# A change to a kernel

A Trainium2 kernel in raw Bass. Each change is traced through the code before it is run; then its result is given, and at the end why.

## The inputs

From the reference program:

~~~python
D_MODEL = 1024
BATCH = 1
SEQ = 512
DEPTH = 2
N_HEADS = 16
N_KV_HEADS = 4
HEAD_DIM = 64
GROUP = N_HEADS // N_KV_HEADS
ATTN_WIDTH = N_HEADS * HEAD_DIM
KV_WIDTH = N_KV_HEADS * HEAD_DIM
WINDOW = 128
BLOCK = 128
ATTN_IN = 2 * ATTN_WIDTH + 2 * KV_WIDTH
POOL_WIDTH = D_MODEL
POOL_WINDOWS = (2, 4, 8, 16)
N_POOL_GROUPS = len(POOL_WINDOWS)
POOL_GC = POOL_WIDTH // N_POOL_GROUPS
POOL_IN = 2 * POOL_WIDTH
N_MIXERS = 2
N_A = (DEPTH + 1) // 2
N_B = DEPTH // 2
EPS = 1e-6
CHUNK = 64
Q_BLOCK = 128
ROPE_THETA = 10000.0
SB_HEAD_DIM = 64
SB_WIDTH = D_MODEL // 2
SB_HEADS = SB_WIDTH // SB_HEAD_DIM
DF_HEAD_DIM = 64
DF_WIDTH = D_MODEL - SB_WIDTH
DF_HEADS = DF_WIDTH // (2 * DF_HEAD_DIM)
MIX_WIDTH = SB_WIDTH + DF_WIDTH
PROJ_WIDTH = 3 * SB_WIDTH + 3 * DF_WIDTH
D_FF = 4 * D_MODEL
_drawn_inputs = setup_inputs
def setup_inputs(seed=0):
    out = dict(first_inputs(seed))
    for name, value in second_inputs(seed + 1).items():
        if name != "x":
            out[name + "_2"] = value
    return out
def setup_inputs(seed=0):
    import zlib
    import numpy as np
    out = dict(_drawn_inputs(seed))
    spreads = {}
    factors = {'attn_sinks': 8.0,
     'attn_norm_2': 4.056,
     'subln_norm_2': 7.766,
     'lam_q2_2': 8.0,
     'mlp_norm_2': 3.682,
     'final_norm_2': 2.845}
    for name, (base, spread) in spreads.items():
        noise = np.random.default_rng([zlib.crc32(name.encode()), seed]).standard_normal(out[name].shape)
        drawn = base * np.exp(spread * noise) if base else spread * noise
        out[name] = __import__('jax').numpy.asarray(drawn.astype(out[name].dtype))
    for name, factor in factors.items():
        out[name] = (out[name] * factor).astype(out[name].dtype)
    return out
~~~

## The kernel

This version passes the check below. Parts that the changes do not touch are left out, as marked.

~~~python
import math
from contextlib import ExitStack
import concourse.bass as bass
from concourse import mybir
F32 = mybir.dt.float32
F32R = mybir.dt.float32r
BF16 = mybir.dt.bfloat16
ALU = mybir.AluOpType
ACT = mybir.ActivationFunctionType
P = 128
EPS = 1e-6
NEG = -1e30
# ... lines 13 to 16 left out
        before = self.n.get(name, 0)
        self.n[name] = before + k
        return before
def make_plan(depth):
    tally = Tally()
# ... lines 22 to 34 left out
        elif k in ("sb_pv", "sb_o", "df_sq"):
# ... lines 36 to 39 left out
    plan = {}
# ... lines 41 to 58 left out
    for l in range(depth):
# ... lines 60 to 76 left out
        for d in range(4):
            first = 4 * (5 + 3 * d)
# ... lines 79 to 82 left out
            out_ = at(first + 14, op="df_pv", d=d)
            at(first + 14, op="df_sq", d=d, of=out_)
            at(first + 18, op="df_f", d=d)
        for p in range(4):
            first = 4 * (18 + 2 * p)
            for i, when in enumerate((0, 2, 5)):
                at(first + when, op="sb_qk", p=p, i=i, last=p == 3 and i == 2)
            for i in range(5):
                at(first + 6 + i, op="sb_t", p=p, i=i)
            out_ = at(first + 11, op="sb_pv", p=p, i=0)
            at(first + 12, op="sb_o", p=p, of=out_)
        order = ["df_f", "df_t", "sb_t", "df_qk", "sb_qk", "df_pv", "sb_pv", "df_sq", "sb_o"]
        for position, step in sorted(todo, key=lambda x: (x[0], order.index(x[1]["op"]))):
            step["part"] = position % 4
# ... lines 97 to 102 stand in the diff
    return plan
def build(nc, x, norm_g, attn_w_in, attn_sinks, attn_w_out, pool_w_in, pool_w_mix, pool_scale,
          pool_w_out, final_g, w_in_2, w_o_2, attn_norm_2, subln_norm_2, lam_q1_2, lam_k1_2,
          lam_q2_2, lam_k2_2, mlp_norm_2, w_ff1_2, w_ff2_2, final_norm_2, rope_table, out):
    S, D = x.shape[1], x.shape[2]
    KT = D // P
    NB = S // P
    DEPTH = w_in_2.shape[0]
    FF = w_ff1_2.shape[2]
    BLOCKS = FF // D
    plan = make_plan(DEPTH)
    LAST_T = plan["tiles"]
    NS = S + NB
# ... lines 116 to 118 left out
    CHUNKS = [(0, 512, [3]), (512, 512, [2, 0]), (1024, 256, [1])]
    ORD = {3: 0, 2: 1, 0: 2, 1: 3}
    POOL_LOW = {0: range(18, 26), 1: range(18, 26)}
    G_NORM, G_FINAL, G_SCALE, G_ATTN, G_MLP, G_LAST, G_SUB = 0, 16, 24, 32, 48, 64, 72
    GROWS = G_SUB + DEPTH
    G_MID = GROWS
    with ExitStack() as ctx:
        def sb(name, shape, dt=F32, c=ctx):
            return c.enter_context(nc.sbuf_tensor(name, shape, dt))
        def sem(name):
# ... lines 129 to 135 stand in the diff
        ident = sb("ident", [P, P])
        mean_w = sb("mean_w", [P, P])
        eps_w = sb("eps_w", [P, P])
        mask_df = sb("mask_df", [P, 512])
        inv_n = sb("inv_n", [P, PAD])
        grow = sb("grow", [GROWS, P])
        gain = sb("gain", [P, GROWS + KT])
        sink = sb("sink", [P, 16])
        lamw = sb("lamw", [P, 64])
        lamd = sb("lamd", [P, 2 * DEPTH])
        lame = sb("lame", [P, 2 * DEPTH])
        neglam = sb("neglam", [P, DEPTH])
        sq = sb("sq", [P, 2, S])
        acc = sb("acc", [P, S])
        rstd, res_rstd, nt = sb("rstd", [P, NS]), sb("res_rstd", [P, NS]), sb("nt", [P, NS])
        small = sb("small", [P, 64])
        tb = sb("tb", [P, 2, S])
        lamv = tb[:, 0, 0:4 * DEPTH * 64].rearrange("p (v n) -> p v n", v=4)
        U = ctx.enter_context(nc.psum_tensor("U", [P, 2, 512], F32))
        Z = ctx.enter_context(nc.psum_tensor("Z", [P, 2048], F32))
        T = ctx.enter_context(nc.psum_tensor("T", [P, 512], F32))
        O = ctx.enter_context(nc.psum_tensor("O", [P, 512], F32))
# ... lines 158 to 162 left out
        v0 = sb("v0", [P, NB, 256], c=a0)
# ... lines 164 to 166 left out
        a0.close()
        a1 = ExitStack()
        pad = sb("pad", [P, 6, PAD + S], c=a1)
        pf = sb("pf", [P, 2, S], c=a1)
        sz = sb("sz", [P, KT, S], c=a1)
# ... lines 172 to 188 stand in the diff
        cs_landed = sem("cs_landed")
        hi_done, lo_done, lo_pool_done = sem("hi_done"), sem("lo_done"), sem("lo_pool_done")
        psum_done, result_taken = sem("psum_done"), sem("result_taken")
        const_f, const_ready = sem("const_f"), sem("const_ready")
        mean_ready = sem("mean_ready")
        gain_done, gain_ready = sem("gain_done"), sem("gain_ready")
        lam_dot, lam_exp = sem("lam_dot"), sem("lam_exp")
        normed_hi_ready, normed_ready = sem("normed_hi_ready"), sem("normed_ready")
        second_hi_ready, second_ready = sem("second_hi_ready"), sem("second_ready")
        xt_ready = sem("xt_ready")
        first_landed, first_hi_done, first_lo_done, xt_copied = (sem(n) for n in ("first_landed", "first_hi_done", "first_lo_done", "xt_copied"))
        sq_ready, acc_done = sem("sq_ready"), sem("acc_done")
        rsqrt_ready, rstd_done = sem("rsqrt_ready"), sem("rstd_done")
        z_done, z_free = sem("z_done"), sem("z_free")
        p0_done, p0_free = sem("p0_done"), sem("p0_free")
        o_done, o_free = sem("o_done"), sem("o_free")
        negm_ready, exp_done, probs_ready = sem("negm_ready"), sem("exp_done"), sem("probs_ready")
        sigmoid_ready, zo_ready = sem("sigmoid_ready"), sem("zo_ready")
        product_ready, pair_ready = sem("product_ready"), sem("pair_ready")
        rope_shifted, rope_done = sem("rope_shifted"), sem("rope_done")
        df_weights_ready, sub_squares_ready = sem("df_weights_ready"), sem("sub_squares_ready")
        sub_ms_ready, sub_rsqrt_ready, df_out_ready = sem("sub_ms_ready"), sem("sub_rsqrt_ready"), sem("df_out_ready")
# ... lines 211 to 216 stand in the diff
        freed, wo_tiles = {}, set()
        for name, part in plan.items():
            if name in ("attn", "pool") or name[0] == "layer":
                for s in part:
                    freed[s["t"]] = s["r"] + s["n"] * (2 if s["kind"][-1] == "v" and s["t"] % 2 == 0 else 1)
                    if s["kind"] == "wo":
                        wo_tiles.add(s["t"])
            elif name[0] == "ff":
                for i in range(16 * BLOCKS):
# ... lines 226 to 230 left out
        MID = 2
# ... lines 232 to 235 left out
        for l in range(DEPTH):
            for w in plan["layer", l]:
                if w["kind"] in ("dfk", "dfq"):
                    rope_of[l, w["kind"], w["j"]] = rope_of_result[w["r"]] = len(rope_of) + 1
        def raw_view(t):
            k = 4 if t in wo_tiles else 8
            n = 4 * 256 // k
# ... lines 243 to 252 stand in the diff
            if n < 2:
                return Z[:, 1024 * head + c:1024 * head + c + w]
            return Z[:, 1024 * head + 512 + c:1024 * head + 512 + c + w]
        def swa_part(head, n):
# ... lines 257 to 259 left out
        pool_tiles = [plan["layer", l][at]["t"] + 2 for l in range(DEPTH) for at in POOL_LOW[l]]
        last_round, second_round = ({(l, st["p"]): st for l in range(DEPTH) for s in plan["layer", l] for st in s["steps"]
# ... lines 262 to 264 left out
        def scores(st, head, n):
            c0 = 1024 * (round_of(st) % 2) + 512 * head + (384 if n == 0 else 0)
            return Z[:, c0:c0 + P * (n + 1)]
        def round_scores(st):
            c0 = 1024 * (round_of(st) % 2)
            return Z[:, c0:c0 + 1024].rearrange("p (h n) -> p h n", h=2)[:, :, 0:CHUNKS[st["i"]][1]]
        def round_weights(st):
            c0, cn, _ = CHUNKS[st["i"]]
# ... lines 273 to 279 left out
        def lo_count(t):
            return t + 1 - sum(u <= t for u in pool_tiles)
        def wait_low(engine, t):
            if t in pool_tiles:
                engine.wait_ge(lo_pool_done, pool_tiles.index(t) + 1)
            else:
                engine.wait_ge(lo_done, lo_count(t))
# ... lines 287 to 290 left out
        def rows(w, c0, n=256):
            return w[:, c0:c0 + n].rearrange("(k p) n -> p k n", p=P)
        def pair_sources():
            w = attn_w_in[0]
            cols = [1024, 1280] + [256 * i for i in range(4)] + [1536 + 256 * i for i in range(4)]
            out_ = [rows(w, c) for c in cols]
# ... lines 297 to 324 left out
        def _(sp):
# ... lines 326 to 329 left out
            def load(p, src, phase, parity):
# ... lines 331 to 336 left out
                dst = raw[:, parity, :].rearrange("p (k n) -> p k n", k=k)
# ... lines 338 to 347 left out
            for l in range(DEPTH):
# ... lines 349 to 351 left out
                with sp.Fori(0, BLOCKS) as b:
                    for i in range(8):
                        if i < 4:
                            src = w_ff1_2[l][:, bass.ds(b * D + 256 * i, 256)].rearrange("(k p) n -> p k n", p=P)
                        else:
                            c = 256 * (i - 4)
                            src = w_ff2_2[l][bass.ds(b * D, D), c:c + 256].rearrange("(k p) n -> p k n", p=P)
# ... lines 359 to 366 left out
        def _(pool):
            g = nc.gpsimd
            def low_part(t):
# ... lines 370 to 372 left out
                src, shape = raw_view(t)
# ... lines 374 to 434 left out
        def _(act):
# ... lines 436 to 442 left out
            def conv(t, loop=None):
                if loop is None:
                    if t >= LAST_T:
                        return
                    act.wait_ge(raw_landed[t // 2 % 2], 16 * (t // 4 + 1))
                    if t >= 4:
                        act.wait_ge(psum_done, freed[t - 4])
                else:
                    act.wait_ge(raw_landed[t // 2 % 2], loop * 64 + 16 * (t // 4 + 1))
                    act.wait_ge(psum_done, loop * 16 + (loop_r[0] + t - 3))
                src, shape = raw_view(t)
                a.activation(w_slot(WH, t, shape), src, ACT.Copy).then_inc(hi_done, 1)
# ... lines 455 to 481 left out
            def prep(row, kt, r, dst=XH, mid=False):
                act.wait_ge(result_taken, r + 1)
                if row is not None:
                    a.activation(dst[:, kt, :], xT[:, kt, :], ACT.Copy, scale=gain[:, row + kt:row + kt + 1]).then_inc(normed_hi_ready, 1)
                for i in range(2 if mid else 1):
                    n = count["sq"]
                    if n >= 2:
                        act.wait_ge(acc_done, n - 1)
                    kw = dict(scale=gain[:, G_FINAL + kt:G_FINAL + kt + 1]) if i else {}
                    a.activation(sq[:, n % 2, :], xT[:, kt, :], ACT.Square, **kw).then_inc(sq_ready, 1)
                    count["sq"] += 1
# ... lines 493 to 686 left out
            for s in plan["pool"]:
# ... lines 688 to 698 left out
                if kind == "mix":
# ... lines 700 to 702 left out
                    for i in range(4):
                        act.wait_ge(result_taken, s["r"] + i + 1)
                        mh(tb[:, i % 2, :], 2 * i + j, XH)
                if kind == "out":
                    prep(G_MID, j, s["r"], dst=MH, mid=True)
            for l in range(DEPTH):
                for at, s in enumerate(plan["layer", l]):
                    t, j = s["t"], s["j"]
                    layer_slot(s, l, plan["layer", l][at - 1] if 1 <= at <= 17 else None)
                    if s["kind"] == "wo" and s["second"]:
                        for i in range(2):
                            prep(G_MLP + 8 * l, 2 * (j - 4) + i, s["r"] + i, dst=MH)
# ... lines 715 to 731 stand in the diff
                ff_block(BLOCKS - 1, last=True)
            stat(plan["last_stat"], S)
            act.wait_ge(rstd_done, 2)
            for m in range(1, 2 * NB, 2):
                n, c = m % NB, 512 * (m // NB)
                act.wait_ge(y_done, m + 1)
                a.activation(yrow[:, n, c:c + 512], y_bank(m), ACT.Copy, scale=rstd[:, S + n:S + n + 1]).then_inc(y_act, 1)
        @block.vector
        def _(dve):
# ... lines 741 to 747 left out
            def conv(t, loop=None):
                if loop is None:
                    if t >= LAST_T:
                        return
                    dve.wait_ge(raw_landed[t // 2 % 2], 16 * (t // 4 + 1))
                    dve.wait_ge(hi_done, t + 1)
                    if t >= 4:
                        dve.wait_ge(psum_done, freed[t - 4])
                else:
                    dve.wait_ge(raw_landed[t // 2 % 2], loop * 64 + 16 * (t // 4 + 1))
                    dve.wait_ge(hi_done, loop * 16 + (t + 1))
                    dve.wait_ge(psum_done, loop * 16 + (loop_r[0] + t - 3))
                src, shape = raw_view(t)
                v.tensor_tensor(w_slot(WL, t, shape), src, w_slot(WH, t, shape).bitcast(F32), ALU.subtract).then_inc(lo_done, 1)
            def prep_lo(row, kt, to=(XH, XL)):
                count["xh"] += 1
                dve.wait_ge(normed_hi_ready, count["xh"])
                v.scalar_tensor_tensor(out=to[1][:, kt, :], in0=xT[:, kt, :], scalar=gain[:, row + kt:row + kt + 1],
                                       in1=to[0][:, kt, :].bitcast(F32), op0=ALU.mult, op1=ALU.subtract).then_inc(normed_ready, 1)
            def stat(st, c0=0):
# ... lines 768 to 770 left out
                c1 = NS if st.get("columns") else S
                y, t = (res_rstd if st.get("res") else rstd)[:, c0:c1], nt[:, c0:c1]
                after(v.scalar_tensor_tensor(out=t, in0=y, scalar=-0.5, in1=y, op0=ALU.mult, op1=ALU.mult))
                v.tensor_tensor(t, t, Z[:, c0:c1], ALU.mult).then_inc(z_free, 1)
                dve.wait_ge(z_free, st["z"] + 1)
# ... lines 776 to 793 left out
            def swa_softmax_a(st):
# ... lines 795 to 798 left out
                for i in range(2):
                    h, b = 2 * j + i, 8 * i
                    for n in range(NB):
                        lo_, hi_ = swa_part(i, n)
# ... lines 803 to 809 left out
            def swa_softmax_b(st):
                j = st["pair"]
                for i in range(2):
# ... lines 813 to 816 left out
                    for n in range(NB):
                        lo_, hi_ = swa_part(i, n)
# ... lines 819 to 821 left out
            def swa_evict(st, i):
                c0, c1 = swa_round(i)
# ... lines 824 to 836 left out
            def df_max(st, l):
# ... lines 838 to 850 left out
                c0, c1 = ((0, 2), (2, 6), (6, 8))[i]
# ... lines 852 to 1046 left out
            def add_x(ps, kt, last, r):
                i = v.tensor_tensor(xT[:, kt, :], xT[:, kt, :], ps, ALU.add)
                i.then_inc(result_taken, 1)
                if last:
                    dve.wait_ge(result_taken, r + 1)
# ... lines 1052 to 1113 left out
            def pooled(j):
# ... lines 1115 to 1118 left out
                src, sh = 2 + j % 2, 2
                while sh < w:
                    dst = 5 if src == 4 else 4
                    after(v.tensor_tensor(pad[:, dst, PAD:], pad[:, src, PAD:], pad[:, src, PAD - sh:PAD + S - sh], ALU.add))
                    src, sh = dst, 2 * sh
# ... lines 1124 to 1130 left out
            for s in plan["pool"]:
# ... lines 1132 to 1143 left out
                ps = result(r)
# ... lines 1145 to 1149 left out
                elif kind == "mix":
                    for i in range(4):
                        if i:
                            ps = result(r + i)
# ... lines 1154 to 1168 left out
            def take(s, i, l):
# ... lines 1170 to 1173 left out
                ps = result(r + i)
                rb = rstd[:, 0:S]
                if kind in ("dfk", "dfq"):
# ... lines 1177 to 1180 left out
                    dve.wait_ge(result_taken, r + 1)
                    v.tensor_tensor(qk[kind][:, j, :], tb[:, 0, :], qk[kind][:, j, :], ALU.add).then_inc(rope_done, 1)
                elif kind == "sbk":
                    v.tensor_tensor(qk[kind][:, j, :], ps, rb, ALU.mult).then_inc(result_taken, 1)
                elif kind == "sbq":
                    v.scalar_tensor_tensor(out=qk[kind][:, j, :], in0=ps, scalar=0.125, in1=rb, op0=ALU.mult, op1=ALU.mult).then_inc(result_taken, 1)
                elif kind in ("dfv", "sbv"):
                    n = 2 * (j % 2) + i
                    c = 256 * (j // 2)
                    v.tensor_scalar(qk[kind][:, n, c:c + 256], ps[:, 0:256], rstd[:, S + n:S + n + 1], None, ALU.mult).then_inc(result_taken, 1)
                elif kind == "wo":
                    if l == 0 and j == 0 and i == 0:
                        dve.wait_ge(xt_ready, KT)
# ... lines 1194 to 1203 left out
            def finish(s, l):
# ... lines 1205 to 1208 left out
                for st in s["steps"]:
                    if st["op"] == "stat":
                        stat(st)
                        if not st.get("res"):
                            v.tensor_tensor(keys[:, 0, :], keys[:, 0, :], rstd[:, 0:S], ALU.mult)
                            for i in range(2):
                                after(v.tensor_tensor(cs[:, i, :], cs[:, i, :], rstd[:, 0:S], ALU.mult))
            for l in range(DEPTH):
# ... lines 1217 to 1219 left out
                    before = plan["layer", l][at - 1] if 1 <= at <= 17 else None
                    layer_slot(s, l, at, before, at not in POOL_LOW[l] and not s.get("second"))
                    if at >= 17:
                        finish(s, l)
                t0, r0 = plan["ff", l]
# ... lines 1225 to 1250 stand in the diff
                ff_block(BLOCKS - 1, last=True)
                count["mh"] += 8 * BLOCKS
                count["usq"] += 8 * BLOCKS
            stat(plan["last_stat"], S)
            dve.wait_ge(rstd_done, 2)
            for m in range(0, 2 * NB, 2):
                n, c = m % NB, 512 * (m // NB)
                dve.wait_ge(y_done, m + 1)
                v.tensor_scalar(yrow[:, n, c:c + 512], y_bank(m), rstd[:, S + n:S + n + 1], None, ALU.mult).then_inc(y_dve, 1)
        @block.tensor
        def _(pe):
            mm = nc.tensor.matmul
            def begin(r, loop=None):
                if r < KT + 2:
                    if r >= KT:
                        pe.wait_ge(result_taken, r - KT + 1)
                    elif r == KT - 1:
                        pe.wait_ge(gain_ready, 1)
                elif loop is None:
                    if r >= 2:
                        pe.wait_ge(result_taken, r - 1)
                else:
                    pe.wait_ge(result_taken, loop * 16 + (r - 1))
                return U[:, r % 2, :]
            def three(o, wh, wl, xh, xl, first, last, **kw):
                mm(o, wl, xh, start=first, stop=False, **kw)
                mm(o, wh, xl, start=False, stop=False, **kw)
                return mm(o, wh, xh, start=False, stop=last, **kw)
            def tile_parts(s, kts=None, ready=None):
                kind, t, r = s["kind"], s["t"], s["r"]
                a, al = operands[s["operand"]]
                def part(i):
# ... lines 1283 to 1288 left out
                    if kind == "wo":
                        res, k0 = r + i // 2, 2 * (i % 2)
                        o = begin(res) if i % 2 == 0 else U[:, res % 2, :]
                        base = 0 if s["second"] else 4
                        for k in range(k0, k0 + 2):
                            if ready and i < 2:
                                pe.wait_ge(second_ready, ready[k])
# ... lines 1296 to 1306 left out
                    elif kind[-1] == "v":
# ... lines 1308 to 1310 left out
                        t2 = t - t % 2
                        s2 = t2 % 4
# ... lines 1313 to 1327 left out
                                pe.wait_ge(ready["sem"], ready[k])
# ... lines 1329 to 1361 left out
            def swa_qk(st):
# ... lines 1363 to 1366 left out
                for n in range(NB):
                    k0 = max(n - 1, 0) * P
# ... lines 1369 to 1372 left out
            def swa_t(st, i):
                c0, c1 = swa_round(i)
# ... lines 1375 to 1397 left out
                    ready = {"sem": normed_ready, **{k: k + 1 for k in range(8)}}
                if kind == "out" and s["j"] == 0:
                    ready = {"sem": second_ready, **{k: k + 1 for k in range(8)}}
# ... lines 1401 to 1419 left out
                    ready = {"sem": normed_ready, **{k: 8 + k + 1 for k in range(8)}}
# ... lines 1421 to 1424 left out
                    ready = {"sem": second_ready, **{c: 16 + n + 1 for n, c in enumerate(kts)}}
# ... lines 1426 to 1454 left out
            def df_turn(st, l):
                d, i = st["d"], st["i"]
                c0, cn, _ = CHUNKS[i]
# ... lines 1458 to 1462 left out
            def sb_turn(st, l):
# ... lines 1464 to 1466 left out
                for k in range(4):
                    if i < 4:
                        head, c0, _ = sb_t_part(i)
# ... lines 1470 to 1485 left out
            def sb_pv(st, l):
# ... lines 1487 to 1489 left out
                pe.wait_ge(result_taken, pair_slot(l, "sbv", 1 + 2 * (p // 2))["r"] + 2)
                pe.wait_ge(o_free, st["o"])
# ... lines 1492 to 1498 left out
            def df_f(st, l):
                pe.wait_ge(df_out_ready, 4 * l + st["d"] + 1)
                pe.wait_ge(p0_free, st["p0"])
# ... lines 1502 to 1504 left out
            m_seen = 24
            for l in range(DEPTH):
                for s in plan["layer", l]:
                    ready = None
                    if s["kind"] == "dfk" and s["j"] == 0:
                        ready = {"sem": normed_ready, **{k: 16 + 16 * l + k + 1 for k in range(8)}}
# ... lines 1511 to 1530 left out
                                sb_pv(st, l)
                        parts[part]()
                    for st in s["steps"]:
                        if st["op"] == "stat":
# ... lines 1535 to 1556 stand in the diff
                m_seen += 8 * BLOCKS
            def y_turn(m):
                half, n = m // NB, m % NB
                for k in range(4):
                    pe.wait_ge(xt_ready, KT + 4 * half + k + 1)
                    i = nc.tensor.transpose(y_bank(m)[:, P * k:P * k + P], xf[:, 4 * half + k, P * n:P * n + P], ident[:])
                i.then_inc(y_done, 1)
# ... lines 1564 to 1570 stand in the diff
            for n in range(NB):
                q = slice(P * n, P * n + P)
                mm(Z[:, 512 + n:513 + n], acc[:, q], mean_w[:, 0:1], start=True, stop=False)
                i = mm(Z[:, 512 + n:513 + n], sq[:, (KT - 1) % 2, q], mean_w[:, 0:1], start=False, stop=True)
            i.then_inc(z_done, 1)
            for m in range(NB, 2 * NB):
                if m > NB:
                    pe.wait_ge(result_taken, r0 + 16 * BLOCKS)
                if m == 2 * NB - 1:
# ... lines 1580 to 1604 left out
~~~

## The check

Each version is built for the chip and then run in the instruction-level simulator with its race detector on. The run must end, and the outputs must be finite and agree with the reference within bounds. A version can fail by a data race, a semaphore race, a deadlock, NaN or inf, wrong values, a read of memory that it has not written, or a refusal by the build. The simulator fills memory that was never written with NaN and refuses most reads of bytes that still belong to an earlier tile.

## Change 1, to the kernel above

~~~diff
--- before.py
+++ after.py
@@ -97,6 +97,7 @@
             s[position // 4]["steps"].append(use_in_place(step))
         plan["ff_stat", l] = use(op="stat")
         plan["ff", l] = (tally.take("t", 64), tally.take("r", 64))
+        plan["ff_free", l] = tuple(tally.n[k] for k in ("z", "p0", "o"))
     plan["last_stat"] = use(op="stat", columns=True)
     plan["o"] = tally.n["o"]
     plan["tiles"] = tally.n["t"]
@@ -129,7 +130,11 @@
             return ctx.enter_context(nc.semaphore(name))
         xT = sb("xT", [P, KT, S])
         XH, XL = sb("XH", [P, KT, S], F32R), sb("XL", [P, KT, S], F32R)
-        MH, ML = sb("MH", [P, KT, S], F32R), sb("ML", [P, KT, S], F32R)
+        m0 = ExitStack()
+        MH = sb("MH", [P, KT, S], F32R, c=m0)
+        m0.close()
+        xf = sb("xf", [P, KT, S])
+        ML = sb("ML", [P, KT, S], F32R)
         operands = {"X": (XH, XL), "M": (MH, ML)}
         raw = sb("raw", [P, 2, KT * 256])
         WH, WL = sb("WH", [P, 4, KT * P], F32R), sb("WL", [P, 4, KT * P], F32R)
@@ -172,17 +177,31 @@
         acc_mid = sb("acc_mid", [P, S], c=a1)
         a1.close()
         a2 = ExitStack()
+        resets = sb("resets", [P, S], c=a2)
         keys, queries, values = (sb(n, [P, 4, S], c=a2) for n in ("keys", "queries", "values"))
         qk = {"dfk": keys, "dfq": queries, "dfv": values, "sbk": keys, "sbq": queries, "sbv": values}
         W = sb("W", [P, 4, 1280], c=a2)
         cs = W[:, 3, 0:2 * S].rearrange("p (a n) -> p a n", a=2)
-        resets = sb("resets", [P, S], c=a2)
         pt = sb("pt", [P, 2, 1280], c=a2)
         a2.close()
         a3 = ExitStack()
-        xf = sb("xf", [P, KT, S], c=a3)
-        yrow = sb("yrow", [P, NB, D], c=a3)
+        sb("over_resets", [P, S], c=a3)
+        TH, TL = sb("TH", [P, 4, 768], F32R, c=a3), sb("TL", [P, 4, 768], F32R, c=a3)
+        EH = sb("EH", [P, 2, 1536], F32R, c=a3)
+        sb("over_cs", [P, 1792], c=a3)
+        EL = sb("EL", [P, 2, 1536], F32R, c=a3)
         a3.close()
+        a3 = ExitStack()
+        sb("under_token_sums", [P, 512 + 3072], c=a3)
+        token_raw = sb("token_raw", [P, 4, 768], c=a3)
+        sb("under_weight_sums", [P, 3072], c=a3)
+        fourth_raw = sb("fourth_raw", [P, S], c=a3)
+        sb("under_sums", [P, 1280], c=a3)
+        sums_raw = sb("sums_raw", [P, 2, 1536], c=a3)
+        a3.close()
+        a4 = ExitStack()
+        yrow = sb("yrow", [P, NB, D], c=a4)
+        a4.close()
         in_landed = [sem("in_landed0"), sem("in_landed1")]
         gains_landed, par_landed = sem("gains_landed"), sem("par_landed")
         raw_landed = [sem("raw_landed0"), sem("raw_landed1")]
@@ -211,6 +230,10 @@
         sb_guarded, sb_summed = sem("sb_guarded"), sem("sb_summed")
         softplus_ready, sb_logs_ready, sb_weights_ready = sem("softplus_ready"), sem("sb_logs_ready"), sem("sb_weights_ready")
         relu_squared = sem("relu_squared")
+        token_sums, token_hi, token_lo = sem("token_sums"), sem("token_hi"), sem("token_lo")
+        weight_sums, sums_hi, sums_lo = sem("weight_sums"), sem("sums_hi"), sem("sums_lo")
+        chain_done, chain_copied = sem("chain_done"), sem("chain_copied")
+        fifth_done, half_added = sem("fifth_done"), sem("half_added")
         dve_step, act_step = sem("dve_step"), sem("act_step")
         y_done, y_dve, y_act = sem("y_done"), sem("y_dve"), sem("y_act")
         stored = sem("stored")
@@ -243,10 +266,22 @@
             return raw[:, t // 2 % 2, :].rearrange("p (k n) -> p k n", k=k)[:, :, n * (t % 2):n * (t % 2) + n], k
         def w_slot(w, t, k):
             return w[:, t % 4, :].rearrange("p (k n) -> p k n", k=k)
+        def blocks_of(w, t):
+            return w[:, t % 4:t % 4 + 2, :].rearrange("p a (h n) -> p (a h) n", h=2)
+        def quarters(t):
+            return raw[:, t // 2 % 2, :].rearrange("p (k j i c) -> p j i k c", k=4, j=2, i=2)
+        def corners(t):
+            return raw[:, t // 2 % 2, :].rearrange("p (k y c) -> p y k c", k=4, y=4)[:, 0::3]
+        def four(ap):
+            return ap.rearrange("p (k c) -> p k c", k=4)
+        def strip(q):
+            first = plan["ff", 0][1] % 2
+            return U[:, first, 0:256], U[:, 1 - first, 0:256], Z[:, 1024 * (q % 2):1024 * (q % 2) + 1024], T[:, 0:256]
         def x_bank(kt):
             return [U[:, 0, :], U[:, 1, :], T[:], Z[:, 1536:2048], O[:], Z[:, 512:1024], Z[:, 1024:1536], Z[:, 0:512]][kt]
         def y_bank(m):
-            return [T[:], Z[:, 1536:2048], O[:], Z[:, 0:512], Z[:, 1024:1536], U[:, 0, :], U[:, 1, :], T[:]][m]
+            first = plan["ff", 0][1] % 2
+            return [O[:], Z[:, 0:512], T[:], U[:, first, :], U[:, 1 - first, :], Z[:, 1024:1536], Z[:, 1536:2048], O[:]][m]
         def swa_scores(head, n):
             w = P if n == 0 else 256
             c = P if n == 0 else 256 * (n % 2)
@@ -715,17 +750,78 @@
                 t0, r0 = plan["ff", l]
                 loop_r[0] = r0 - t0
                 def ff_block(b, first=False, last=False):
-                    for i in range(16):
-                        if t0 + 16 * (BLOCKS - 1) + i + 2 < LAST_T or not last:
+                    for i in range(8):
+                        if i < 6:
                             conv(t0 + i + 2, b)
+                        elif i == 6:
+                            first_halves_hi(t0 + 8, b, (psum_done, b * 16 + (r0 + 6)))
+                            sums_hi_of(0, b, 0)
+                        else:
+                            sums_hi_of(0, b, 1)
+                            sums_hi_of(0, b, 2)
+                            last_quarter_hi(t0 + 8, b, r0 + 6)
                         if first and i == 0:
                             stat(plan["ff_stat", l])
-                        if i < 8:
-                            act.wait_ge(result_taken, b * 16 + (r0 + i + 1))
-                            a.activation(sq[:, i % 2, :], tb[:, i % 2, :], ACT.Square).then_inc(relu_squared, 1)
-                            a.activation(XH[:, i, :], tb[:, i % 2, :], ACT.Square).then_inc(second_hi_ready, 1)
-                        elif last:
-                            prep(G_ATTN + 8 * (l + 1) if l < DEPTH - 1 else None, i - 8, r0 + 16 * b + i, dst=MH)
+                        kp = i // 2
+                        act.wait_ge(result_taken, b * 16 + (r0 + i + 1))
+                        a.activation(sq[:, i % 2, :], tb[:, i % 2, :], ACT.Square).then_inc(relu_squared, 1)
+                        if i % 2 == 0:
+                            act.wait_ge(token_sums, b * 12 + (w0 + 3 * kp + 1))
+                            a.activation(XH[:, i, :], sq[:, 0, :], ACT.Copy).then_inc(second_hi_ready, 1)
+                        else:
+                            a.activation(XH[:, i, :], tb[:, 1, :], ACT.Square).then_inc(second_hi_ready, 1)
+                            act.wait_ge(token_sums, b * 12 + (w0 + 3 * kp + 3))
+                            a.activation(TH[:, kp, :], token_raw[:, kp, :], ACT.Copy).then_inc(token_hi, 1)
+                    for q in range(4):
+                        t = t0 + 8 + 2 * q
+                        chain_copy(q, b, 0)
+                        if q < 3:
+                            sums_hi_of(q + 1, b, 0)
+                            sums_hi_of(q + 1, b, 1)
+                            first_halves_hi(t + 2, b, (psum_done, b * 16 + (r0 + 8 + 2 * q)))
+                            chain_copy(q, b, 1)
+                            sums_hi_of(q + 1, b, 2)
+                            last_quarter_hi(t + 2, b, r0 + 8 + 2 * q)
+                        else:
+                            if not last or t + 16 * (BLOCKS - 1) + 2 < LAST_T:
+                                conv(t + 2, b)
+                            chain_copy(q, b, 1)
+                            if not last or t + 16 * (BLOCKS - 1) + 2 < LAST_T:
+                                conv(t + 3, b)
+                        if last and q:
+                            for kt in (2 * q - 2, 2 * q - 1):
+                                prep(G_ATTN + 8 * (l + 1) if l < DEPTH - 1 else None, kt, r0 + 16 * b + 8 + kt, dst=MH)
+                    if last:
+                        for kt in (6, 7):
+                            prep(G_ATTN + 8 * (l + 1) if l < DEPTH - 1 else None, kt, r0 + 16 * b + 8 + kt, dst=MH)
+                def first_halves_hi(t, b, busy):
+                    act.wait_ge(raw_landed[t // 2 % 2], b * 64 + 16 * (t // 4 + 1))
+                    act.wait_ge(*busy)
+                    a.activation(blocks_of(WH, t)[:, 0:2].rearrange("p j (k c) -> p j k c", k=4), quarters(t)[:, :, 0], ACT.Copy).then_inc(hi_done, 1)
+                def last_quarter_hi(t, b, r_busy):
+                    act.wait_ge(raw_landed[t // 2 % 2], b * 64 + 16 * (t // 4 + 1))
+                    act.wait_ge(psum_done, b * 16 + r_busy)
+                    a.activation(four(blocks_of(WH, t)[:, 2]), quarters(t)[:, 1, 1], ACT.Copy).then_inc(hi_done, 1)
+                def sums_hi_of(q, b, i):
+                    t = t0 + 8 + 2 * q
+                    act.wait_ge(weight_sums, b * 12 + (w0 + 3 * q + i + 1))
+                    if i == 0:
+                        dst, src = EH[:, q % 2, 0:1024], sums_raw[:, q % 2, 0:1024]
+                    elif i == 1:
+                        dst, src = EH[:, q % 2, 1024:1536], sums_raw[:, q % 2, 1024:1536]
+                    else:
+                        dst, src = blocks_of(WH, t)[:, 3], fourth_raw[:]
+                    a.activation(dst, src, ACT.Copy).then_inc(sums_hi, 1)
+                def chain_copy(q, b, i):
+                    p1, u, z, _ = strip(q)
+                    act.wait_ge(chain_done, b * 8 + (c0 + 2 * q + i + 1))
+                    if i == 0:
+                        dst, src = u, p1
+                    else:
+                        dst = z.rearrange("p (a h n) -> p a h n", a=2, h=2)[:, :, 1]
+                        src = u.unsqueeze(1).broadcast_to([P, 2, 256])
+                    a.activation(dst, src, ACT.Copy).then_inc(chain_copied, 1)
+                w0, c0, h0 = 12 * BLOCKS * l, 8 * BLOCKS * l, 4 * BLOCKS * l
                 ff_block(0, first=True)
                 with act.Fori(1, BLOCKS - 1) as b:
                     ff_block(b)
@@ -1225,26 +1321,152 @@
                 loop_r[0] = r0 - t0
                 m0 = count["mh"]
                 u0 = count["usq"]
+                w0, h0, k0 = 12 * BLOCKS * l, 4 * BLOCKS * l, 4 * BLOCKS * l
+                def corner_sums(q, b):
+                    t = t0 + 8 + 2 * q
+                    dve.wait_ge(raw_landed[t // 2 % 2], b * 64 + 16 * (t // 4 + 1))
+                    if q >= 2:
+                        dve.wait_ge(psum_done, b * 16 + (r0 + 8 + 2 * q - 2))
+                    shared = quarters(t)[:, 0, 1].unsqueeze(1).broadcast_to([P, 2, 4, P])
+                    out_ = sums_raw[:, q % 2, 0:1024].rearrange("p (j k c) -> p j k c", j=2, k=4)
+                    v.tensor_tensor(out_, corners(t), shared, ALU.subtract).then_inc(weight_sums, 1)
+                def third_sum(q, b):
+                    t = t0 + 8 + 2 * q
+                    dve.wait_ge(weight_sums, b * 12 + (w0 + 3 * q + 1))
+                    v.tensor_tensor(four(sums_raw[:, q % 2, 1024:1536]), four(sums_raw[:, q % 2, 512:1024]), quarters(t)[:, 0, 0],
+                                    ALU.add).then_inc(weight_sums, 1)
+                def fourth_sum(q, b):
+                    t = t0 + 8 + 2 * q
+                    dve.wait_ge(weight_sums, b * 12 + (w0 + 3 * q + 2))
+                    v.tensor_tensor(four(fourth_raw[:]), quarters(t)[:, 1, 0], four(sums_raw[:, q % 2, 1024:1536]),
+                                    ALU.subtract).then_inc(weight_sums, 1)
+                def first_halves_lo(q, b):
+                    t = t0 + 8 + 2 * q
+                    dve.wait_ge(hi_done, b * 16 + (t + 1))
+                    if q == 0:
+                        dve.wait_ge(psum_done, b * 16 + (r0 + 6))
+                    elif q == 1:
+                        dve.wait_ge(psum_done, b * 16 + (r0 + 8))
+                    hi, lo_ = (blocks_of(w, t)[:, 0:2].rearrange("p j (k c) -> p j k c", k=4) for w in (WH, WL))
+                    v.tensor_tensor(lo_, quarters(t)[:, :, 0], hi.bitcast(F32), ALU.subtract).then_inc(lo_done, 1)
+                def sums_lo_of(q, b, i):
+                    t = t0 + 8 + 2 * q
+                    if i == 0:
+                        dve.wait_ge(sums_hi, b * 12 + (w0 + 3 * q + 2))
+                        dve.wait_ge(weight_sums, b * 12 + (w0 + 3 * q + 3))
+                        hi, lo_, src = EH[:, q % 2, :], EL[:, q % 2, :], sums_raw[:, q % 2, :]
+                    else:
+                        dve.wait_ge(sums_hi, b * 12 + (w0 + 3 * q + 3))
+                        hi, lo_, src = blocks_of(WH, t)[:, 3], blocks_of(WL, t)[:, 3], fourth_raw[:]
+                    v.tensor_tensor(lo_, src, hi.bitcast(F32), ALU.subtract).then_inc(sums_lo, 1)
+                def last_quarter_lo(q, b):
+                    t = t0 + 8 + 2 * q
+                    dve.wait_ge(hi_done, b * 16 + (t + 2))
+                    if q >= 2:
+                        dve.wait_ge(psum_done, b * 16 + (r0 + 8 + 2 * q - 2))
+                    hi, lo_ = four(blocks_of(WH, t)[:, 2]), four(blocks_of(WL, t)[:, 2])
+                    v.tensor_tensor(lo_, quarters(t)[:, 1, 1], hi.bitcast(F32), ALU.subtract).then_inc(lo_done, 1)
+                def token_tile(i, b):
+                    kp = i // 2
+                    c0, c1 = slice(0, 256), slice(256, 512)
+                    dve.wait_ge(relu_squared, b * 8 + (u0 + i + 1))
+                    if i % 2 == 0:
+                        v.tensor_tensor(sq[:, 0, c1], sq[:, 0, c0], sq[:, 0, c1], ALU.subtract).then_inc(token_sums, 1)
+                    else:
+                        v.tensor_tensor(token_raw[:, kp, c0], sq[:, 1, c1], sq[:, 0, c1], ALU.subtract).then_inc(token_sums, 1)
+                    dve.wait_ge(second_hi_ready, b * 8 + (m0 + i + 1))
+                    v.tensor_tensor(XL[:, i, :], sq[:, i % 2, :], XH[:, i, :].bitcast(F32), ALU.subtract).then_inc(second_ready, 1)
+                    if i % 2:
+                        dve.wait_ge(token_sums, b * 12 + (w0 + 3 * kp + 2))
+                        v.tensor_tensor(token_raw[:, kp, c1], sq[:, 1, c0], token_raw[:, kp, c0], ALU.subtract)
+                        v.scalar_tensor_tensor(out=token_raw[:, kp, 512:768], in0=token_raw[:, kp, c0], scalar=-1.0, in1=sq[:, 0, c0],
+                                               op0=ALU.mult, op1=ALU.subtract).then_inc(token_sums, 1)
+                def token_low(kp, b):
+                    dve.wait_ge(token_hi, b * 4 + (k0 + kp + 1))
+                    v.tensor_tensor(TL[:, kp, :], token_raw[:, kp, :], TH[:, kp, :].bitcast(F32), ALU.subtract).then_inc(token_lo, 1)
+                def add_first(q, b):
+                    dve.wait_ge(chain_copied, b * 8 + (2 * h0 + 2 * q + 1))
+                    p1, _, _, _ = strip(q)
+                    v.tensor_tensor(xT[:, 2 * q, 0:256], xT[:, 2 * q, 0:256], p1, ALU.add).then_inc(half_added, 1)
+                def add_right(q, b):
+                    _, _, _, e = strip(q)
+                    dve.wait_ge(fifth_done, b * 4 + (h0 + q + 1))
+                    right = xT[:, 2 * q:2 * q + 2, 256:512]
+                    v.tensor_tensor(right, right, e.unsqueeze(1).broadcast_to([P, 2, 256]), ALU.add).then_inc(half_added, 1)
+                def add_lower(q, b):
+                    dve.wait_ge(psum_done, b * 16 + (r0 + 8 + 2 * q + 2))
+                    _, _, z, _ = strip(q)
+                    v.tensor_tensor(xT[:, 2 * q + 1, 0:256], xT[:, 2 * q + 1, 0:256], z[:, 256:512], ALU.add).then_inc(half_added, 1)
+                def add_tops(q, b):
+                    _, _, z, _ = strip(q)
+                    dve.wait_ge(half_added, b * 12 + (w0 + 3 * q + 2))
+                    v.tensor_tensor(xT[:, 2 * q, :], xT[:, 2 * q, :], z[:, 512:1024], ALU.add).then_inc(result_taken, 1)
+                def add_bottoms(q, b):
+                    _, _, z, _ = strip(q)
+                    dve.wait_ge(half_added, b * 12 + (w0 + 3 * q + 3))
+                    v.tensor_tensor(xT[:, 2 * q + 1, :], xT[:, 2 * q + 1, :], z[:, 0:512], ALU.add).then_inc(result_taken, 1)
+                def after_layer(kt, b):
+                    dve.wait_ge(result_taken, r0 + 16 * b + 8 + kt + 1)
+                    if l < DEPTH - 1:
+                        prep_lo(G_ATTN + 8 * (l + 1), kt, (MH, ML))
+                    else:
+                        v.tensor_scalar(xf[:, kt, :], xT[:, kt, :], gain[:, G_LAST + kt:G_LAST + kt + 1], None, ALU.mult).then_inc(xt_ready, 1)
                 def ff_block(b, first=False, last=False):
-                    for i in range(16):
-                        if t0 + 16 * (BLOCKS - 1) + i + 2 < LAST_T or not last:
+                    for i in range(8):
+                        if i < 6:
                             conv(t0 + i + 2, b)
+                        elif i == 6:
+                            first_halves_lo(0, b)
+                            fourth_sum(0, b)
+                        else:
+                            sums_lo_of(0, b, 0)
                         if first and i == 0:
                             stat(plan["ff_stat", l])
+                        if i in (2, 4, 6):
+                            token_low(i // 2 - 1, b)
                         ps = result(r0 + i, b)
-                        if i < 8:
-                            v.scalar_tensor_tensor(out=tb[:, i % 2, :], in0=ps, scalar=0.0, in1=rstd[:, 0:S], op0=ALU.max,
-                                                   op1=ALU.mult).then_inc(result_taken, 1)
-                            dve.wait_ge(relu_squared, b * 8 + (u0 + i + 1))
-                            dve.wait_ge(second_hi_ready, b * 8 + (m0 + i + 1))
-                            v.tensor_tensor(XL[:, i, :], sq[:, i % 2, :], XH[:, i, :].bitcast(F32), ALU.subtract).then_inc(second_ready, 1)
-                        else:
-                            kt = i - 8
-                            add_x(ps, kt, last, r0 + 16 * b + i if last else None)
-                            if last and l < DEPTH - 1:
-                                prep_lo(G_ATTN + 8 * (l + 1), kt, (MH, ML))
-                            elif last:
-                                v.tensor_scalar(xf[:, kt, :], xT[:, kt, :], gain[:, G_LAST + kt:G_LAST + kt + 1], None, ALU.mult).then_inc(xt_ready, 1)
+                        v.scalar_tensor_tensor(out=tb[:, i % 2, :], in0=ps, scalar=0.0, in1=rstd[:, 0:S], op0=ALU.max,
+                                               op1=ALU.mult).then_inc(result_taken, 1)
+                        if i == 5:
+                            corner_sums(0, b)
+                        token_tile(i, b)
+                        if i == 5:
+                            third_sum(0, b)
+                    sums_lo_of(0, b, 1)
+                    token_low(3, b)
+                    last_quarter_lo(0, b)
+                    for q in range(4):
+                        t = t0 + 8 + 2 * q
+                        if q < 3:
+                            corner_sums(q + 1, b)
+                        if q:
+                            add_lower(q - 1, b)
+                            add_tops(q - 1, b)
+                        if q < 3:
+                            third_sum(q + 1, b)
+                            fourth_sum(q + 1, b)
+                            sums_lo_of(q + 1, b, 0)
+                            first_halves_lo(q + 1, b)
+                        add_first(q, b)
+                        if q:
+                            add_bottoms(q - 1, b)
+                        if q < 3:
+                            sums_lo_of(q + 1, b, 1)
+                            last_quarter_lo(q + 1, b)
+                        elif not last or t + 16 * (BLOCKS - 1) + 2 < LAST_T:
+                            conv(t + 2, b)
+                            conv(t + 3, b)
+                        add_right(q, b)
+                        if last and q:
+                            after_layer(2 * q - 2, b)
+                            after_layer(2 * q - 1, b)
+                    add_lower(3, b)
+                    add_tops(3, b)
+                    if last:
+                        after_layer(6, b)
+                    add_bottoms(3, b)
+                    if last:
+                        after_layer(7, b)
                 ff_block(0, first=True)
                 with dve.Fori(1, BLOCKS - 1) as b:
                     ff_block(b)
@@ -1535,22 +1757,91 @@
                             stat(st)
                 m_seen += 8
                 t0, r0 = plan["ff", l]
+                w0, c0, k0 = 12 * BLOCKS * l, 8 * BLOCKS * l, 4 * BLOCKS * l
+                z_free_, p0_free_, o_free_ = plan["ff_free", l]
+                def product(out_, w, x, kps, first, last, wide=None):
+                    for kp in kps:
+                        c = slice(P * kp, P * kp + P)
+                        hi, lo_ = w[0][:, c], w[1][:, c]
+                        opens = first and kp == 0
+                        if opens and wide:
+                            mm(wide[0], lo_, wide[1], start=True, stop=False)
+                        else:
+                            mm(out_, lo_, x[0](kp), start=opens, stop=False)
+                        mm(out_, hi, x[1](kp), start=False, stop=False)
+                        i = mm(out_, hi, x[0](kp), start=False, stop=last and kp == 3)
+                    return i
+                def tokens(x, k, c0):
+                    return tuple(lambda kp, m=m: m[:, k(kp), c0:c0 + 256] for m in x)
+                def ff_pair(q, b, first=False):
+                    t, r = t0 + 8 + 2 * q, r0 + 8 + 2 * q
+                    p1, u, z, e = strip(q)
+                    a11, a12, a22, s4 = ((blocks_of(WH, t)[:, n], blocks_of(WL, t)[:, n]) for n in range(4))
+                    s3, s1, s2 = ((EH[:, q % 2, 512 * n:512 * n + 512], EL[:, q % 2, 512 * n:512 * n + 512]) for n in range(3))
+                    even, odd, same = (lambda kp: 2 * kp), (lambda kp: 2 * kp + 1), (lambda kp: kp)
+                    b11, t1 = tokens((XH, XL), even, 0), tokens((XH, XL), even, 256)
+                    b21, b22 = tokens((XH, XL), odd, 0), tokens((XH, XL), odd, 256)
+                    t2, t4, t3 = (tokens((TH, TL), same, 256 * n) for n in range(3))
+                    every = range(4)
+                    def copied(i):
+                        pe.wait_ge(chain_copied, b * 8 + (c0 + 2 * q + i + 1))
+                    pe.wait_ge(lo_done, b * 16 + lo_count(t))
+                    if first and q == 0:
+                        pe.wait_ge(z_free, z_free_)
+                        pe.wait_ge(p0_free, p0_free_)
+                        pe.wait_ge(o_free, o_free_)
+                    if q >= 2:
+                        pe.wait_ge(result_taken, b * 16 + (r - 2))
+                    else:
+                        pe.wait_ge(result_taken, b * 16 + (r0 + 7))
+                    if q:
+                        pe.wait_ge(half_added, b * 12 + (w0 + 3 * q - 1))
+                    for kp in every:
+                        if q == 0:
+                            pe.wait_ge(second_ready, b * 8 + (m_seen + 2 * kp + 1))
+                        product(p1, a11, b11, [kp], True, True)
+                    if q == 0:
+                        pe.wait_ge(result_taken, b * 16 + (r0 + 8))
+                    mm(u, a11[0][:, 0:P], b11[0](0), start=True, stop=False).then_inc(chain_done, 1)
+                    if q == 0:
+                        pe.wait_ge(second_ready, b * 8 + (m_seen + 8))
+                    product(z[:, 512:768], a12, b21, every, True, False, wide=(z[:, 512:1024], XH[:, 1, :]))
+                    if q == 0:
+                        pe.wait_ge(sums_lo, b * 8 + (c0 + 2 * q + 1))
+                        product(e, s1, t1, [0, 1], True, True)
+                    pe.wait_ge(lo_done, b * 16 + lo_count(t + 1))
+                    for kp in every:
+                        if q == 0:
+                            pe.wait_ge(token_lo, b * 4 + (k0 + kp + 1))
+                        product(z[:, 0:256], a22, t4, [kp], True, False, wide=(z[:, 0:512], TH[:, 0, 256:768]))
+                    if q:
+                        pe.wait_ge(sums_lo, b * 8 + (c0 + 2 * q + 1))
+                    copied(0)
+                    product(u, s2, t2, every, False, True).then_inc(chain_done, 1)
+                    product(e, s1, t1, every if q else [2, 3], True, True).then_inc(fifth_done, 1)
+                    copied(1)
+                    product(z[:, 256:512], s3, t3, every, False, True)
+                    pe.wait_ge(sums_lo, b * 8 + (c0 + 2 * q + 2))
+                    product(z[:, 768:1024], s4, b22, every, False, True).then_inc(psum_done, 2)
                 def ff_block(b, first=False):
-                    for i in range(16):
+                    for i in range(8):
                         t, r = t0 + i, r0 + i
                         pe.wait_ge(lo_done, b * 16 + lo_count(t))
-                        o = begin(r, b)
+                        if first or i >= 2:
+                            o = begin(r, b)
+                        else:
+                            pe.wait_ge(half_added, b * 12 + (w0 - 1))
+                            o = U[:, r % 2, :]
                         for k in range(KT):
                             if first and i == 0:
                                 pe.wait_ge(normed_ready, 24 + 16 * l + k + 1)
-                            if i == 8:
-                                pe.wait_ge(second_ready, b * 8 + (m_seen + k + 1))
-                            h_, l_ = (MH, ML) if i < 8 else (XH, XL)
                             c = slice(P * k, P * k + P)
-                            last = three(o, WH[:, t % 4, c], WL[:, t % 4, c], h_[:, k, :], l_[:, k, :], k == 0, k == KT - 1)
+                            last = three(o, WH[:, t % 4, c], WL[:, t % 4, c], MH[:, k, :], ML[:, k, :], k == 0, k == KT - 1)
                         last.then_inc(psum_done, 1)
                         if first and i == 0:
                             stat(plan["ff_stat", l])
+                    for q in range(4):
+                        ff_pair(q, b, first)
                 ff_block(0, first=True)
                 with pe.Fori(1, BLOCKS) as b:
                     ff_block(b)
@@ -1564,7 +1855,10 @@
             st = plan["last_stat"]
             pe.wait_ge(z_free, st["z"])
             pe.wait_ge(o_free, plan["o"])
+            pe.wait_ge(result_taken, r0 + 16 * BLOCKS - 2)
             for m in range(NB):
+                if m == 2:
+                    pe.wait_ge(half_added, 12 * BLOCKS * DEPTH - 1)
                 y_turn(m)
             pe.wait_ge(acc_done, sum(sums))
             pe.wait_ge(sq_ready, sum(squares))
~~~

### Trace

1. The hunks, in order.
 - Plan: adds `plan["ff_free", l]`, a snapshot of the z, p0 and o tallies.
 - `xf` is laid over `MH`.
 - a2: `resets` moves to the front.
 - a3 holds `TH/TL/EH/EL`, with `token_raw`, `fourth_raw` and `sums_raw` over the same range. `yrow` gets its own stack.
 - Ten semaphores are added.
 - View helpers are added, `strip` uses U, Z and T, and `y_bank` is permuted.
 - ACT, DVE and PE: the second feed-forward product becomes a seven-product 2x2 scheme over four pairs `q`.
 - Tail: new waits before `y_turn`.

2. Algebra. In `quarters`, index j is the K-block and i is the output block, so A11=[0,0], A12=[1,0], A21=[0,1], A22=[1,1]. `corner_sums` gives s3=A11-A21 and s1=A22-A21. Then s2=s1+A11 and s4=A12-s2. Tokens: t1=B11-B12, t2=B22-t1, t4=B21-t2, t3=-t2-B11=-(B22+B12). The signs look odd for Winograd. Negating A's first column and B's first row gives S1=s1, S2=s2, S4=s4, S3=-s3, T1=t1, T2=t2, T3=-t3, T4=-t4. S3·T3 equals s3·t3, and -A22·T4 equals +A22·t4. So the additions all have the right sign.

3. Destinations. C11 = p1 (`add_first`) + `z[512:768]` (`add_tops`). C12 = e + `z[768:1024]`, which is U2+P3. C21 = `z[256:512]` (`add_lower`) + `z[0:256]`. C22 = e + `z[256:512]` (`add_bottoms`). Here U2 = P1+P6 is formed in u. All four match.

4. Written bits. Can a matmul accumulate on ACT data? The Trainium skill's PSUM page says ACT writes leave the bits alone and that a matmul without `first_mm` adds where the bit is set. The dummy `mm(u, ..., start=True)` sets u's 256 columns. The `wide` matmuls set 512 columns in each z bank. `chain_copy` then overwrites u, `z[256:512]` and `z[768:1024]`. No later start falls in those banks before the adds. For q=0, e is split `[0,1]` then `[2,3]`, and only kp==0 opens it. Closed.

5. Bank conflicts. Copy 0 reads p1 and writes u while PE writes z. Copy 1 reads u and writes z after `chain_done` on the s2 product, while PE writes only T until `copied(1)`. Reuse of p1 and T: PE waits `half_added >= 12b+w0+3q-1`. Increments run first0, right0, lower0, first1, right1..., so right(q-1) is number 3q-1. z of q-2: `result_taken >= r-2` is r0+8+2q-2, both results of q-2. q=0 waits r0+7 for p1's bank and r0+8 for u's.

6. Next block. At i=0,1 PE waits `half_added, b*12+(w0-1)`, increment 11 of the previous block. First3 is 10 and right3 is 11, so p1 is free. The u bank was cleared by PE's own `copied(1)` wait. Stat at the first block: `z_free`, `p0_free` and `o_free` reach the snapshot before q=0.

7. Weight slots. t0+8 uses slots 0,1 when t0 is a multiple of 4 (t0 comes from a tally mostly left out). `first_halves_hi` waits psum_done r0+6, so results r0..r0+5 are complete. For q+1 it waits r0+8+2q: pair q-1 complete. `conv(t0+16)` waits r0+13; psum_done steps 12 to 14, so pair 2 is complete. Tile t0+17 waits r0+14. `hi_done` and `lo_done` each rise by 2 per pair, and `psum_done` by 2: 16 per block.

8. Layout in words. a2: resets 0-512, keys to 2560, queries to 4608, values to 6656, W to 11776, pt to 14336; cs is 10496-11520. a3: TH 512-3584, TL 3584-6656, EH 6656-9728, EL 11520-14592. Second view: token_raw 3584-6656 on TL, fourth_raw 9728-10240, sums_raw 11520-14592 on EL. Does anything touch resets or cs? None of these buffers does. Does in-place splitting lose a raw sum? `sums_lo_of(q,b,0)` waits sums_hi 2 and weight_sums 3, so every reader has finished. `corner_sums(q)` for q>=2 waits for pair q-2, the last reader of that EL slot; q=0 and q=1 follow `result(r0+5)`.

9. Is there space? Permanent: 131072 (xT, XH, XL, MH, ML, raw, WH, WL) + 1536 + 2048 + 64 (if PAD is 16) + 512 + 328 + 64 + 256 + 40 + 4096 + 2048 + 6192 + 256 + 4096 = 152608 bytes. Adding 58368 makes 210976, against about 208 KiB. It fits by about 1,800 bytes on the printed allocations. A hidden permanent tensor could alter that.

10. Token phase. i=0: ACT squares into sq[0], DVE rewrites the right half, and ACT copies to XH after token_sums w0+1. At i=1 DVE reads that half; its earlier wait on `second_hi_ready` covers it. `token_raw` c0 is waited on at w0+3kp+2 before t4 and t3. The t4 op has no increment. Could ACT read TH's source early? The t3 op behind it increments, and the skill calls the VectorE queue strict FIFO with its pipeline emptied between ops. ACT waits count 3kp+3 before rewriting sq[0]. Three per kp is 12 per block.

11. Deadlock, first pair. PE p1 needs `first_halves_lo(0)`, which DVE issues at i=6 after ACT's hi at i=6, needing psum r0+6. DVE i=7 needs sums_hi 2, which ACT gives at the start of i=7. q=0: ACT copies p1, then does sums_hi 1,0 and 1,1. DVE can pass sums_lo(1,0), first_halves_lo(1) and add_first(0). PE needs sums_lo 1, token_lo 4 and lo t+1, all issued before DVE's q loop. A middle turn, q=2, needs result_taken r0+10, given at q=1 after `add_first(1)`. Last, q=3: `conv(t+3)` waits on ACT after copy (3,1), which needs PE's s2 product. No cycle.

12. Tail. m=0 uses O and m=1 uses Z[0:512]; `r0+16*BLOCKS-2` means pair 2 was taken. m=2 (T) and m=3 (U first) wait `12*BLOCKS*DEPTH-1`, covering right3 and first3. m=4 uses the u bank, already copied. m>=5 waits for all results. `xf` over MH: written after pair 0's results, when PE has passed i=7; `prep` with row None writes no MH.

13. `resets` now starts where `pad` starts. Is it written only after the pooling phase? The lines that write it are left out. Its former place was past the end of the a1 buffers, so an early write with a narrow guard would now hit `pad`. Not decidable here.

14. Operands. `corners` and `quarters` give three free dims. The skill describes tensor_tensor as three 3-D patterns without saying whether partition counts. Engine writes to PSUM are fp32. GpSimd gets no new PSUM access. Each z bank is on one engine at a time.

15. Weighing. No fault is established. The riskiest new access is ACT writing U2 into both z banks between PE's groups; `copied(1)` and the ordered `chain_done` close it. Remaining doubt lies in the hidden writer of `resets`, the thin space margin and the pattern dimensions. The forecast is a pass.

Verdict before the run: it passes the check (chance of passing: 77 in 100).

### Result

The version passed the check. It also gave the right result on a Trainium2 chip.

## Why change 1 passed

A near version failed with a data race:

~~~text
PsumBankConflict: PSUM bank conflict (core 0): PE WRITE(T) and the earlier DVE READ(T) both use PSUM bank 6, partitions 0-31, and nothing orders them: the earlier instruction is DVE instruction #1900 and engine PE is only synchronized with DVE instructions through #1899.
Prior Instruction I-7132 : DVE TensorTensor wait:S[fifth_done]>=32 out=[dt.float32@xT_set+3328:[[4096, 128], [512, 2], [1, 256]]] in=[dt.float32@xT_set+3328:[[4096, 128], [512, 2], [1, 256]], dt.float32@T_set:[[512, 128], [0, 2], [1, 256]]] op=AluOpType.add  update:S[half_added]++1
[cut]
~~~

From that version to this one:

~~~diff
--- before.py
+++ after.py
@@ -281,5 +281,6 @@
             return [U[:, 0, :], U[:, 1, :], T[:], Z[:, 1536:2048], O[:], Z[:, 512:1024], Z[:, 1024:1536], Z[:, 0:512]][kt]
         def y_bank(m):
-            return [T[:], Z[:, 1536:2048], O[:], Z[:, 0:512], Z[:, 1024:1536], U[:, 0, :], U[:, 1, :], T[:]][m]
+            first = plan["ff", 0][1] % 2
+            return [O[:], Z[:, 0:512], T[:], U[:, first, :], U[:, 1 - first, :], Z[:, 1024:1536], Z[:, 1536:2048], O[:]][m]
         def swa_scores(head, n):
             w = P if n == 0 else 256
@@ -1857,4 +1858,6 @@
             pe.wait_ge(result_taken, r0 + 16 * BLOCKS - 2)
             for m in range(NB):
+                if m == 2:
+                    pe.wait_ge(half_added, 12 * BLOCKS * DEPTH - 1)
                 y_turn(m)
             pe.wait_ge(acc_done, sum(sums))
~~~

The easiest place to break is the tail. PE starts the output transposes once `result_taken` reaches `r0 + 16 * BLOCKS - 2`, which covers pair 2 of the last block but not pair 3. Pair 3's `add_right` may still be reading T.

The near version's `y_bank` gave T to m=0 and had no further wait. The `xt_ready` waits for that turn need only xf tiles 0 to 3, and DVE writes those before `add_right(3)`. The message names this pair: a PE write to T against the DVE add that waited `fifth_done` >= 32 and increments `half_added`. With 4 blocks and 2 layers, 4*4*2 = 32 is that last add, and PE was synchronized only through the instruction before it.

Here m=0 takes O and m=1 takes `Z[:, 0:512]`, which pair 2 has released. T waits until m=2, behind `pe.wait_ge(half_added, 12 * BLOCKS * DEPTH - 1)`. That is count 95 of 96, exactly `add_right(3)`. It also covers `add_first(3)`, count 94, whose U bank m=3 takes.

The old m=1 bank, `Z[:, 1536:2048]`, belonged to pair 3 and lacked a wait too; not run.

The trace in hindsight. The forecast was right. Step 12 decided it: it paired O and `Z[0:512]` with pair 2's release, and T and the first U bank with "right3 and first3". The last step ranked the ACT writes of U2 as riskiest, while the near version broke at the tail.

The recounts agree: `half_added` 94 and 95 for pair 3's first two adds, and 58368 bytes of overlay in a3.

Step 7 took the alignment of t0, and step 9 took PAD and the hidden tensors, from lines left out; step 13 left the writer of `resets` open. The pass settles the space doubt and step 14's doubt over operand dimensions. It shows no fault from the moved `resets` in the run made.

To carry over. When a changed accumulation scheme releases PSUM banks through several semaphores, check each later reuse of a bank against the count of its last reader, and give the earliest reuses to the banks released first.
